# A change to a kernel

A Trainium2 kernel in raw Bass. Each change is traced through the code before it is run; then its result is given, and at the end why.

## The inputs

From the reference program:

~~~python
D_MODEL = 1024
BATCH = 1
SEQ = 512
DEPTH = 2
N_A_LAYERS = DEPTH // 2
N_B_LAYERS = DEPTH - N_A_LAYERS
FOX_HEADS = 16
FOX_HEAD_DIM = D_MODEL // FOX_HEADS
FOX_WIDTH = FOX_HEADS * FOX_HEAD_DIM
FOX_IN_COLS = 3 * FOX_WIDTH + FOX_HEADS
MLA_HEADS = 8
QK_NOPE_DIM = 128
QK_ROPE_DIM = 64
V_HEAD_DIM = 128
Q_LORA_RANK = 384
KV_LORA_RANK = 256
ROPE_BASE = 10000.0
D_FF = 4 * D_MODEL
Q_BLOCK = 128
EPS = 1e-6
DEPTH_2 = 1
N_BRANCH = 4
MIX = D_MODEL // 4
ML_HEADS = 4
ML_DH = MIX // ML_HEADS
ML_CHUNK = 64
GLA_HEADS = 4
GLA_DH = MIX // GLA_HEADS
GLA_RANK = 16
GLA_TAU = 16.0
GLA_CHUNK = 16
CONF_WIDTH = 31
SC_WIDTH = 3
FFN_WIDTH = 3
FFN_HIDDEN = ((8 * D_MODEL // 3 + 255) // 256) * 256
IN_WIDTH = sum(w for _, w in IN_SPLITS)
_drawn_inputs = setup_inputs
def setup_inputs(seed=0):
    out = dict(first_inputs(seed))
    for name, value in second_inputs(seed + 1).items():
        if name != "x":
            out[name + "_2"] = value
    return out
def setup_inputs(seed=0):
    import zlib
    import numpy as np
    out = dict(_drawn_inputs(seed))
    spreads = {}
    factors = {'norm_mix_g': 3.139,
     'kv_norm_g': 8.0,
     'mla_kv_a_norm_g': 7.94,
     'mla_q_a_norm_g': 8.0,
     'tm_post_g_2': 3.706,
     'cm_pre_g_2': 2.943,
     'cm_post_g_2': 4.022,
     'ml_i_bias_2': 64.0,
     'ml_f_bias_2': 51.592,
     'ml_norm_g_2': 8.0,
     'gla_a_bias_2': 6.506,
     'gla_norm_g_2': 8.0,
     'conf_dw_b_2': 8.0,
     'conf_ln_g_2': 8.0,
     'conf_ln_b_2': 44.5,
     'conf_out_b_2': 30.17,
     'merge_gate_b_2': 8.0}
    for name, (base, spread) in spreads.items():
        noise = np.random.default_rng([zlib.crc32(name.encode()), seed]).standard_normal(out[name].shape)
        drawn = base * np.exp(spread * noise) if base else spread * noise
        out[name] = __import__('jax').numpy.asarray(drawn.astype(out[name].dtype))
    for name, factor in factors.items():
        out[name] = (out[name] * factor).astype(out[name].dtype)
    return out
~~~

## The kernel

This version passes the check below. Parts that the changes do not touch are left out, as marked.

~~~python
from contextlib import ExitStack
import numpy as np
import concourse.bass as bass
from concourse import mybir
F32 = mybir.dt.float32
F32R = mybir.dt.float32r
BF16 = mybir.dt.bfloat16
I32 = mybir.dt.int32
ACT = mybir.ActivationFunctionType
ALU = mybir.AluOpType
AX_X = mybir.AxisListType.X
P = 128
T = 512
D = 1024
KT = D // P
PANEL = KT * P
QB = T // P
# ... lines 18 to 29 left out
QKT = Q_RANK // P
# ... lines 31 to 37 left out
DH = MIX // HEADS
# ... lines 39 to 45 left out
HID = ((8 * D // 3 + 255) // 256) * 256
# ... lines 47 to 55 left out
RUNS = (
    ("qkv", 3 * FOX_PAIRS), ("fox_out", KT), ("ff_a", 2 * FF_CHUNKS * KT), ("low", QKT + KVKT + 1),
    ("mla", 2 * MLA_HEADS), ("mla_out", KT), ("ff_b", 2 * FF_CHUNKS * KT), ("mix_in", N_MIX_IN),
    ("merge", (BRANCHES + 1) * KT), ("w_o", KT), ("ffn2", 2 * HID_T + 3 * KT),
)
PANEL0, at = {}, 0
for _name, _n in RUNS:
# ... lines 63 to 69 stand in the diff
LAST = 4
HALVES = [slice(h * T // 2, (h + 1) * T // 2) for h in range(2)]
FF_ORDER = (("u", 0), ("u", 1), ("d", 0), ("u", 2), ("d", 1), ("u", 3), ("d", 2), ("d", 3))
FFN2_ORDER = (("u", 0), ("u", 1), ("d", 0), ("u", 2), ("d", 1), ("d", 2))
VEC_COLS = (
# ... lines 75 to 79 left out
    ("fox_bf", 1), ("ml_bi", 1), ("ml_bf", 1), ("eps", 1), ("eps2", 1), ("one", 1),
)
VEC, at = {}, 0
# ... lines 83 to 86 left out
def panels(w):
    k, n = w.shape
    return w.reshape(k // P, P, n // P, P).transpose(2, 1, 0, 3).reshape(-1)
def one_panel(w):
    k, n = w.shape
    return w.reshape(k // P, P, n).transpose(1, 0, 2).reshape(-1)
def lay_out(i):
# ... lines 94 to 102 left out
    def ffn(layer):
        up, down = f["ffn_w_up"][layer], f["ffn_w_down"][layer]
# ... lines 105 to 110 left out
    s.append(panels(np.concatenate([w, swapped], axis=1)))
# ... lines 112 to 122 left out
    at = 8 * MIX + 2 * HEADS
# ... lines 124 to 130 left out
    for half in range(2):
        s.append(one_panel(narrow[half * D // 2:(half + 1) * D // 2]))
    gla = np.concatenate([gla[:, 3 * MIX:], gla[:, :3 * MIX]], axis=1)
    for part in (conf, sc, ml, gla):
        s.append(panels(part))
    def gate_panels(j):
        for b in range(BRANCHES):
            s.append(one_panel(gate[:, b * D + j * P:b * D + (j + 1) * P]))
    gate_panels(0)
    for j in range(KT):
        cols = slice(j * P, (j + 1) * P)
        if j + 1 < KT:
            gate_panels(j + 1)
        branch = [f[n][0][:, cols] for n in ("w_ml_out_2", "w_gla_out_2", "w_conf_out_2", "w_sc_out_2")]
# ... lines 145 to 155 stand in the diff
                s.append(panels(up[:, j * P:(j + 1) * P]))
                s.append(panels(up[:, HID + j * P:HID + (j + 1) * P]))
        else:
            s.append(panels(down[first[c] * P:first[c + 1] * P]))
    out["wstream"] = np.concatenate(s)
    out["wsmall"] = one_panel(w_f).reshape(P, -1)
    out["ada"] = np.ascontiguousarray(f["ada_w_2"][0].T)
    out["gla_a2"] = np.ascontiguousarray(f["gla_w_a2_2"][0])
    out["cvec"] = np.ascontiguousarray(f["c_2"])
    out["xT"] = np.ascontiguousarray(f["x"][0].T.reshape(KT, P, T).transpose(1, 0, 2)).reshape(P, KT * T)
    v = np.zeros((P, N_VEC), np.float32)
    def put(name, x):
        x = np.asarray(x).reshape(-1)
# ... lines 169 to 205 left out
class Steps:
    def __init__(self, sem):
        self.sem, self.count, self.moved = sem, 0, 0
    def mark(self, ins):
        ins.then_inc(self.sem, 1)
        self.count += 1
        return self.moved + self.count
# ... lines 213 to 219 left out
def program(nc, d, out, crow):
    with ExitStack() as ctx:
        def sb(name, shape, dt=F32):
            return ctx.enter_context(nc.sbuf_tensor(name, shape, dt))
        def sem(name):
            return ctx.enter_context(nc.semaphore(name))
        x = sb("x", [P, KT, T])
        b_hi = [sb(f"b_hi{i}", [P, KT, T], F32R) for i in range(3)]
        with nc.sbuf_tensor("early", [P, KT, T], F32) as early:
# ... lines 229 to 235 left out
        ident = sb("ident", [P, P])
        mask_q = sb("mask_q", [P, P])
        ident_b, mask_b = sb("ident_b", [P, P], BF16), sb("mask_b", [P, P], BF16)
        mean_sq = sb("mean_sq", [P, P])
        small = sb("small", [P, 64])
# ... lines 241 to 243 left out
        bank = [ctx.enter_context(nc.psum_tensor(f"bank{i}", [P, T], F32)) for i in range(8)]
        acc = bank[0:2]
        s_bank = bank[2:5]
        t_bank = bank[5:7]
        c_bank = bank[7]
        def ar(i, n=1):
            return arena[:, i:i + n, :].rearrange("p a t -> p (a t)")
        def col(name, k=0):
            return vec[:, VEC[name] + k:VEC[name] + k + 1]
        rstd, ssum = ar(0), ar(2)
        sq = [ar(3), ar(4)]
        eps = col("eps")
# ... lines 256 to 324 left out
        early_gate = [early[:, i, :] for i in range(EARLY)]
# ... lines 326 to 332 left out
        def gate_at(j, m, b):
            return early_gate[BRANCHES * j + b] if isinstance(j, int) and j < 2 else gate[m][b]
# ... lines 335 to 343 stand in the diff
        up_bank = acc + s_bank[0:2]
        last_bank = acc + s_bank[0:2]
# ... lines 346 to 349 left out
        rmin, rsum, rinv = small[:, 0:8], small[:, 8:16], small[:, 16:24]
        P_AT = [P * i * (i + 1) // 2 for i in range(QB)]
        FOX_PARTS = (((3, 0),), ((2, 0), (0, 3 * P)), ((1, 0),))
        TURNS = ((0,), (1, 3), (2,))
        T_AT = [0, P * QB, 2 * P * QB, P * (2 * QB - 1)]
# ... lines 355 to 362 left out
        prep_hi, prep_lo = sem("prep_hi"), sem("prep_lo")
        norm_sum, norm_rstd, root_ln = sem("norm_sum"), sem("norm_rstd"), sem("root_ln")
# ... lines 365 to 380 left out
        u_out, u_sum, xu_sum, mix_mean = (sem(n) for n in ("u_out", "u_sum", "xu_sum", "mix_mean"))
        x_sq, x_sum, res_sq, res_sum, gain_step = (sem(n) for n in ("x_sq", "x_sum", "res_sq", "res_sum", "gain_step"))
# ... lines 383 to 397 left out
        gw_set, gs_ready, gs_read, kd_turned, kd_read = (
            sem(n) for n in ("gw_set", "gs_ready", "gs_read", "kd_turned", "kd_read"))
# ... lines 400 to 405 stand in the diff
        N_CONST2 = 6
        TILES = {name: n for name, n in RUNS}
        TILES["mla"], TILES["merge"] = 4 * MLA_HEADS, 2 * BRANCHES * KT
        TILE0, before = {}, 0
        for name, _ in RUNS:
            TILE0[name] = before
            before += TILES[name]
        FREE0 = dict(TILE0, w_o=TILE0["mix_in"], ffn2=TILE0["mix_in"] + KT)
# ... lines 414 to 416 left out
        PREP0 = {"fox": 0, "ff_a": KT, "mla": 2 * KT, "cq": 3 * KT, "ckv": 3 * KT + QKT,
# ... lines 418 to 421 left out
        NORM = {"fox": 0, "ff_a": 1, "mla": 2, "cq": 3, "ckv": 4, "ff_b": 5, "x2": 6,
# ... lines 423 to 425 left out
        FFN2_STEPS, first = [], 0
# ... lines 427 to 436 left out
        def _(sp):
# ... lines 438 to 449 left out
            sp.dma_start(ident[:], d["ident"]).then_inc(const_in, 16)
# ... lines 451 to 495 left out
        def _(pool):
            pool.memset(fz[1], 1.0).then_inc(ones_set, 1)
            pool.memset(mean_sq[:], 1.0 / D).then_inc(ones_set, 1)
# ... lines 499 to 516 left out
            pool.wait_ge(hid_lo, HID0["ffn2"])
# ... lines 518 to 525 left out
                pool.memset(conf_pad[:, i * CONF_PAD:i * CONF_PAD + CONF_W - 1], 0.0).then_inc(pads_set, 1)
                pool.memset(sc_pad[:, i * SC_PAD:i * SC_PAD + SC_W - 1], 0.0).then_inc(pads_set, 1)
# ... lines 528 to 533 stand in the diff
                for k in range(n):
                    if before_k is not None:
# ... lines 536 to 542 left out
            def panel_ready(g):
                pe.wait_ge(w_lo_done, g + 1)
# ... lines 545 to 547 left out
            def tile(g, t, slot, buf, n=KT, before_k=None, free=None):
                panel_ready(g)
                bank_free(t if free is None else free)
                products(acc[slot][:], slot, n, lambda k: b_hi[buf][:, k, :],
                         lambda k: b_lo[buf][:, k, :], 0, P, before_k=before_k).then_inc(mm_done, 1)
            def begin(run, p, buf, k0, k1):
# ... lines 554 to 556 left out
                for k in range(k0, k1):
# ... lines 558 to 562 left out
                    last = nc.tensor.matmul(dst, wlo, b_hi[buf][:, k, :], start=False, stop=(k == KT - 1),
                                            skip_group_check=True)
                if k1 == KT:
                    last.then_inc(mm_done, 1)
            def segment(run, first, n, buf, lead=None, before_k=None, depth=KT, begun=False):
                g0, t0, f0 = PANEL0[run] + first, TILE0[run] + first, FREE0[run] + first
# ... lines 569 to 578 left out
            def ready_k(base):
                return lambda k: pe.wait_ge(prep_lo, base + k + 1)
            def sum_squares(norm, prepared, squares=ssum):
                pe.wait_ge(prep_lo, prepared)
                if norm == "fox":
                    pe.wait_ge(ones_set, 2)
                else:
                    pe.wait_ge(norm_rstd, NORM[norm])
                    pe.wait_ge(ctx_lo, CTX0["mla"] + (MLA_HEADS if NORM[norm] >= NORM["ff_b"] else 0))
                nc.tensor.matmul(c_bank[:], mean_sq[:], squares, start=True, stop=True).then_inc(norm_sum, 1)
            def logits(n, m):
                for u, rows in enumerate(((3,), (2,), (1, 0))):
                    if not (isinstance(n, int) and n == 0):
                        pe.wait_ge(p_exp, 3 * n + (u - 2))
                    for qb in rows:
# ... lines 594 to 597 left out
                        nc.tensor.matmul(dst, qa[m][0][:, q], ka[m][0][:, 0:w], start=(qb != 0), stop=False,
                                         skip_group_check=True)
                        nc.tensor.matmul(dst, qa[m][1][:, q], k_rope[:, 0:w], start=False, stop=False,
                                         skip_group_check=True)
# ... lines 602 to 637 left out
            def forget_gates():
                pe.wait_ge(const_in, 16 * N_CONST)
                pe.wait_ge(ws_lo_done, 1)
                for k in range(KT):
                    hi, lo = ws_hi[:, k * FOX_HEADS:(k + 1) * FOX_HEADS], ws_lo[:, k * FOX_HEADS:(k + 1) * FOX_HEADS]
                    dst = s_bank[0][0:FOX_HEADS, :]
                    nc.tensor.matmul(dst, hi, b_hi[0][:, k, :], start=(k == 0), stop=False)
                    nc.tensor.matmul(dst, hi, b_lo[0][:, k, :], start=False, stop=False)
                    last = nc.tensor.matmul(dst, lo, b_hi[0][:, k, :], start=False, stop=(k == KT - 1))
                last.then_inc(f_mm, 1)
# ... lines 648 to 662 left out
            def pair_context(a, vm, c_end):
                pe.wait_ge(t_free, c_end)
                for kb in range(QB):
                    w = T - P * kb
                    for h in range(2):
                        rows = slice(FOX_DH * h, FOX_DH * (h + 1))
                        last = nc.tensor.matmul(c_bank[rows, P * kb:T],
                                                v_tok[vm][:, P * kb + FOX_DH * h:P * kb + FOX_DH * (h + 1)],
                                                probs_t[h][:, T_AT[kb]:T_AT[kb] + w], start=(kb == 0), stop=(kb == QB - 1),
                                                skip_group_check=True)
# ... lines 673 to 757 left out
            g0, t0 = PANEL0["low"], TILE0["low"]
# ... lines 759 to 826 left out
            for f in range(KT):
# ... lines 828 to 834 left out
                last = nc.tensor.matmul(s_bank[2][:], narrow_hi[half][:, n], b_lo[0][:, f, :], start=False, stop=(f == KT - 1),
                                        skip_group_check=True)
                if f % (KT // 2) == KT // 2 - 1:
                    last.then_inc(mm_done, 1)
                last = nc.tensor.matmul(acc[0][:], early_hi[0][:, w], b_lo[0][:, f, :], start=False, stop=(f == KT - 1),
                                        skip_group_check=True)
# ... lines 841 to 902 left out
            def floors(c):
                pe.wait_ge(den_abs, c + 1)
                pe.wait_ge(row_em, 1)
                for m in range(2):
                    rows = slice(DH * m, DH * (m + 1))
                    at = P * (2 * c + m)
                    last = nc.tensor.matmul(head_bank[1 - m][rows, :], sel[:, at:at + DH], row_b, start=True, stop=True,
                                            skip_group_check=True)
# ... lines 911 to 947 left out
            g0, t0 = PANEL0["merge"], TILE0["merge"]
# ... lines 949 to 1059 left out
                merge_tile(2 * jj, 0)
                merge_tile(2 * jj + 1, 1)
# ... lines 1062 to 1076 stand in the diff
                    nc.tensor.matmul(up_bank[p][:], early_hi[p][:, w], b_hi[0][:, f, :], start=(f == 0), stop=False,
                                     skip_group_check=True)
                    nc.tensor.matmul(up_bank[p][:], early_lo[p][:, w], b_hi[0][:, f, :], start=False, stop=False,
                                     skip_group_check=True)
                def third(p, f):
                    ins = nc.tensor.matmul(up_bank[p][:], early_hi[p][:, f * P:(f + 1) * P], b_lo[0][:, f, :], start=False,
                                           stop=(f == KT - 1), skip_group_check=True)
                    if f == KT - 1:
                        ins.then_inc(mm_done, 1)
# ... lines 1086 to 1097 left out
                for s in range(2):
                    panel_ready(g0 + EARLY_W + s)
                    pe.wait_ge(acc_free, f0 + s + 1)
                    products(acc[s][:], s, KT, lambda k: b_hi[0][:, k, :], lambda k: b_lo[0][:, k, :], 0, P).then_inc(mm_done, 1)
                with pe.Fori(EARLY_W // 2 + 1, FFN2_CHUNKS[0]) as half:
                    for s in range(2):
                        tile(2 * half + (g0 + s), 2 * half + (TILE0["ffn2"] + s), s, 0, free=2 * half + (f0 + s))
# ... lines 1105 to 1113 left out
            def last_tile(p, h, lead=None):
# ... lines 1115 to 1122 left out
                for k in range(n):
# ... lines 1124 to 1129 left out
                    ins = nc.tensor.matmul(dst, last_lo[p][:, w], hi, start=False, stop=(k == n - 1))
                ins.then_inc(mm_done, 1)
            def last_sum(h):
                at = HALVES[h]
                pe.wait_ge(half_sum, (LAST - 1) * (h + 1))
                if h == 0:
                    pe.wait_ge(norm_rstd, NORM["ffn_y"])
                nc.tensor.matmul(c_bank[:, at], mean_sq[:], ssum[:, at], start=True, stop=False)
                pe.wait_ge(half_sq, LAST * (h + 1))
                nc.tensor.matmul(c_bank[:, at], mean_sq[:], sq[(LAST - 1) % 2][:, at], start=False, stop=True)\
                    .then_inc(norm_sum, 1)
# ... lines 1141 to 1146 left out
        def _(act):
            def split(half, slot, width, used, to=None):
                act.wait_ge(w_in[slot], 16 * half + 16)
                if used is not None:
                    act.wait_ge(mm_done, used)
                to = w_hi[slot][:, 0:width] if to is None else to
                nc.scalar.activation(to, w_raw[slot][:, 0:width], ACT.Copy).then_inc(w_hi_done, 1)
# ... lines 1154 to 1183 left out
            def prepare(np, src, tile_free, k, s, gain, dst, width=D):
# ... lines 1185 to 1188 left out
                for buf, at, g in zip(dst[0], dst[1], gain):
                    g_col = vec[:, bass.ds(k + VEC[g], 1)]
                    act.activation(b_hi[buf][:, bass.ds(k + at, 1), :].rearrange("p a t -> p (a t)"), src, ACT.Copy,
                                   scale=g_col)
# ... lines 1193 to 1198 left out
            def inverse_root(dst, mean, bias, done):
                act.wait_ge(root_ln, roots.mark(act.activation(dst, mean, ACT.Ln, bias=bias)))
                act.activation(dst, dst, ACT.Exp, scale=-0.5).then_inc(done, 1)
            def root(norm, dst=rstd, bias=eps):
                act.wait_ge(norm_sum, NORM[norm] + 1)
                inverse_root(dst, c_bank[:], bias, norm_rstd)
# ... lines 1205 to 1210 left out
            for k in range(KT):
                if k % (KT // X_PARTS) == 0:
                    act.wait_ge(x_in[k // (KT // X_PARTS)], 16)
                act.activation(b_hi[0][:, k, :], x[:, k, :], ACT.Copy, scale=col("mix_g0", k)).then_inc(prep_hi, 1)
                if k == 0:
                    act.wait_ge(w_first, 16)
                    act.activation(w_hi[0][:, 0:PANEL // 2], w_raw[0][:, 0:PANEL // 2], ACT.Copy).then_inc(first_hi, 1)
                if k == 1:
                    act.wait_ge(w_in[0], 16)
                    act.activation(w_hi[0][:, PANEL // 2:PANEL], w_raw[0][:, PANEL // 2:PANEL], ACT.Copy).then_inc(w_hi_done, 1)
            act.wait_ge(vec_in, 16)
            act.wait_ge(const_in, 16 * N_CONST)
            act.activation(ws_hi, ws_raw, ACT.Copy).then_inc(ws_hi_done, 1)
            for k in range(KT):
                if k >= 2:
                    act.wait_ge(start_sum, k - 1)
                act.activation(sq[k % 2], x[:, k, :], ACT.Square).then_inc(start_sq, 1)
# ... lines 1228 to 1241 left out
            def read_probs(n, m, c, par):
                if not (isinstance(n, int) and n < 2):
                    act.wait_ge(pv_done, n - 1)
                for u, (at, w) in enumerate(((0, T), (T, T), (2 * T, T // 2))):
                    act.wait_ge(t_ready, c + (u + 1))
                    act.activation(probs_t[m][:, at:at + w], t_bank[(par + u) % 2][:, 0:w], ACT.Copy).then_inc(t_free, 1)
            def read_values(m, c, par):
                act.wait_ge(t_ready, c + 1)
                act.activation(v_tok[m], t_bank[par][:], ACT.Copy).then_inc(t_free, 1)
# ... lines 1251 to 1262 left out
            def read_pair(a, units, c, bank):
                for i, (h, u) in enumerate(units):
# ... lines 1265 to 1268 left out
                    act.activation(probs_t[h][:, at:at + w], t_bank[(bank + i) % 2][:, 0:w], ACT.Copy).then_inc(t_free, 1)
            def fox_step(pp, m, attend=True, late=True):
# ... lines 1271 to 1273 left out
                def split_next(i):
                    split(3 * pp + (3 * m + i) // 2, (m + i) % 2, PANEL,
                          3 * p + (i - 1))
# ... lines 1277 to 1287 stand in the diff
                    read_values(o, c + 2 if late else 0, o if late else 0)
                    pair_exponentials(p - 1, o, 0)
                    split_next(2)
                if late:
                    read_pair(p - 2, ((1, 1), (1, 2)), c + 3, m)
                if attend:
# ... lines 1294 to 1296 left out
                if attend:
                    split_next(3)
# ... lines 1299 to 1322 left out
            def ffn(run, hid, before, norm, last_mid):
                for i, (what, c) in enumerate(FF_ORDER):
                    t0 = TILE0[run] + i * KT
                    def square(j, s, t0=t0, c=c):
# ... lines 1327 to 1332 left out
                        act.activation(b_hi[hid[c % 2]][:, bass.ds(j, 1), :].rearrange("p a t -> p (a t)"), ff_s[s],
                                       ACT.Copy).then_inc(sq_hi, 1)
# ... lines 1335 to 1341 left out
            def start(norm):
                root(norm)
                if norm == "ff_b":
# ... lines 1345 to 1347 left out
                    act.activation(final_w[:], final_w[:], ACT.Ln, bias=eps).then_inc(gain_step, 1)
                    act.wait_ge(gain_step, 2)
                    act.activation(final_w[:], final_w[:], ACT.Exp, scale=0.5).then_inc(gain_step, 1)
# ... lines 1351 to 1507 left out
            def denominators(c):
# ... lines 1509 to 1513 left out
                for m in range(2):
                    own_rows, sums = slice(DH * m, DH * (m + 1)), slice(DH * (1 - m), DH * (2 - m))
# ... lines 1516 to 1571 left out
            def keys_read(c):
                act.wait_ge(kd_turned, c + 1)
                act.activation(gla_b[c], s_bank[2][:], ACT.Copy).then_inc(kd_read, 1)
# ... lines 1575 to 1586 left out
            def gate_kept(n):
                act.wait_ge(mm_done, t0 + n + 1)
                j, b = n // BRANCHES, n % BRANCHES
                act.activation(early_gate[n], s_bank[n % 2][:], ACT.Identity, bias=col("gate_b", b * KT + j)).then_inc(gate_early, 1)
# ... lines 1591 to 1625 left out
            def gate_of(j, m, b):
                early = isinstance(j, int) and j < 2
                bank = s_bank[(BRANCHES * j + b) % 2] if early else gate_bank[b]
                act.wait_ge(mm_done, 8 * j + (t0 + b - 3))
                if not early:
# ... lines 1631 to 1633 left out
            def merged_high(j, m):
                act.wait_ge(merge_out, j + 1)
# ... lines 1636 to 1642 stand in the diff
                act.wait_ge(x_done, KT)
                act.activation(sq_x[m], x_tile(k), ACT.Square).then_inc(res_sq, 1)
            def merge_tile(j, jj, m):
                for p, used in enumerate((-8, -4, -3, -2, -1)):
                    i = 5 * m + p - 1
                    split(5 * jj + (half0 + i // 2), i % 2, PANEL, 8 * j + (t0 + used))
# ... lines 1649 to 1662 left out
            w_o_split(0, TILE0["w_o"] - BRANCHES)
            merged_high(KT - 2, 0)
            ready_root()
            def mixed(j):
                s, gain = j % 2, mod[:, 2 * KT + j:2 * KT + j + 1]
                act.wait_ge(prep_lo, j + (PREP0["mix_y"] - 1))
                act.wait_ge(mm_done, j + (TILE0["w_o"] + 1))
                act.activation(sq[s], acc[s][:], ACT.Square).then_inc(prep_hi, 1)
                act.activation(ar(y_at + j), acc[s][:], ACT.Copy, scale=gain).then_inc(u_out, 1)
                if j >= 2:
# ... lines 1673 to 1679 stand in the diff
            merged_high(KT - 1, 1)
            for k in range(KT - 2, KT):
                x_squares(k, k % 2)
# ... lines 1683 to 1708 stand in the diff
                    act.preload_act_table_set("silu_and_others")
            lead0 = lead1 = nothing
            for what, c, first in FFN2_STEPS:
                n, f0 = FFN2_CHUNKS[c], FREE0["ffn2"] + first
                hid_buf, hid0 = b_hi[1 + c % 2], HID0["ffn2"] + HID_AT[c]
                half0, t0 = (PANEL0["ffn2"] + first) // 2, TILE0["ffn2"] + first
                if what == "u":
                    def tap(j, is_v, t0=t0, hid_j=hid0 - HID0["ffn2"], last=2 * HID_T, bank=acc):
                        act.wait_ge(mm_done, 2 * j + (t0 + is_v + 1))
                        w_at = VEC["ffn_w"] + 2 * last + is_v * HID_T + hid_j
                        if not (isinstance(j, int) and j == 0 and hid_j == 0):
                            act.wait_ge(hid_lo if is_v else hid_out, j + (hid_j + (HID0["ffn2"] if is_v else 0)))
                        act.activation(hid_v if is_v else hid_a, bank[is_v][:], ACT.Copy,
                                       scale=vec[:, bass.ds(j + w_at, 1)]).then_inc(tap_last, 1)
# ... lines 1723 to 1770 left out
            def last_squares(p, h):
# ... lines 1772 to 1775 left out
                elif h == 0:
                    act.wait_ge(prep_lo, PREP0["ffn_y"] + KT - LAST - 1 + p)
# ... lines 1778 to 1796 left out
        def _(dve):
            steps = Steps(dve_step)
            def own(ins):
                dve.wait_ge(dve_step, steps.mark(ins))
            def split(half, slot, width=PANEL, early=None):
                dve.wait_ge(w_hi_done, 2 * half + (slot + 1))
                lo, hi = (w_lo[slot][:, 0:width], w_hi[slot][:, 0:width]) if early is None else early
                dve.tensor_tensor(lo, w_raw[slot][:, 0:width], hi.bitcast(F32), ALU.subtract).then_inc(w_lo_done, 1)
# ... lines 1805 to 1854 left out
            def root_set(norm):
                dve.wait_ge(norm_rstd, NORM[norm] + 1)
# ... lines 1857 to 1882 left out
            dve.tensor_tensor(ws_lo, ws_raw, ws_hi.bitcast(F32), ALU.subtract).then_inc(ws_lo_done, 1)
            for k in range(KT):
# ... lines 1885 to 1887 left out
                dve.tensor_tensor(ssum, ssum, sq[k % 2], ALU.add).then_inc(start_sum, 1)
# ... lines 1889 to 1911 left out
            def forget_gates():
                dve.wait_ge(f_mm, 1)
                z, s, a = fz[2], fz[3], fz[0]
                own(dve.tensor_tensor(s, s_bank[0][0:FOX_HEADS, :], rstd[0:FOX_HEADS, :], ALU.mult))
                own(dve.tensor_scalar(z, s, col("fox_bf")[0:FOX_HEADS, :], None, ALU.add))
                dve.scalar_tensor_tensor(s, z, -1.0, z, ALU.mult, ALU.max).then_inc(f_abs, 1)
            def sum_forget_gates():
                z, s, a = fz[2], fz[3], fz[0]
                dve.wait_ge(f_ln, 2)
                dve.wait_ge(ones_set, 2)
                own(dve.scalar_tensor_tensor(a, z, 0.0, s, ALU.min, ALU.subtract))
                dve.tensor_tensor_scan(z, fz[1], a, 0.0, ALU.mult, ALU.add).then_inc(f_cum, 1)
            def pair_rows(dst, t, slot, scale):
                dve.wait_ge(mm_done, t + 1)
                dve.scalar_tensor_tensor(dst, acc[slot][:], scale, rstd, ALU.mult, ALU.mult).then_inc(acc_free, 1)
            def pair_minima(a, m, part):
                for h in range(2):
# ... lines 1929 to 1931 left out
                    for qb, at in FOX_PARTS[part]:
                        w, c = P * (qb + 1), 4 * h + qb
                        last = dve.tensor_tensor_reduce(out=pair_probs[m][h][:, P_AT[qb]:P_AT[qb] + w], in0=src[:, at:at + w],
                                                        in1=c_row[m][h][:, 0:w], scale=1.0, scalar=3.0e38, op0=ALU.add,
                                                        op1=ALU.min, accum_out=rmin[:, c:c + 1])
                    last.then_inc(row_min, 1)
            def pair_normalise(a, m, h):
                dve.wait_ge(p_exp, 6 * a + (h + 5))
                own(dve.reciprocal(rinv[:, 4 * h:4 * h + 4], rsum[:, 4 * h:4 * h + 4]))
                for qb in range(QB):
# ... lines 1942 to 1944 left out
            def fox_step(pp, m, attend=True, late=True):
                p = 2 * pp + m
                if attend:
# ... lines 1948 to 1958 stand in the diff
                    dve.wait_ge(crow_in[1 - m], 32 * pp + 32 * m)
# ... lines 1960 to 1962 left out
                if attend:
# ... lines 1964 to 1967 left out
                if attend:
# ... lines 1969 to 1971 left out
                dve.wait_ge(mm_done, 3 * p + 3)
# ... lines 1973 to 1980 stand in the diff
                steps.enter(pp - 1, 4)
                fox_step(pp, 0)
                fox_step(pp, 1)
            steps.leave(FOX_PAIRS // 2 - 1)
# ... lines 1985 to 2007 left out
            def ffn(run, hid, evac, post, norm, last_post, beside):
                for i, (what, c) in enumerate(FF_ORDER):
                    t0 = TILE0[run] + i * KT
                    def relu(j, s, t0=t0, c=c):
# ... lines 2012 to 2015 left out
                        dve.scalar_tensor_tensor(ff_t[s], acc[s][:], 0.0, rstd, ALU.max, ALU.mult).then_inc(acc_free, 1)
                    def low(j, s, c=c):
                        n = j + (HID0[run] + c * KT)
                        dve.wait_ge(sq_hi, n + 1)
                        dve.tensor_tensor(b_tile(b_lo[hid[c % 2]], j), ff_s[s],
                                          b_tile(b_hi[hid[c % 2]], j).bitcast(F32), ALU.subtract).then_inc(hid_lo, 1)
# ... lines 2022 to 2166 left out
            def normed(n0, k, scale, row):
                if n0 + k >= 4:
                    dve.wait_ge(h_lo, n0 + k - 3)
                dve.scalar_tensor_tensor(mod_t[k % 4], x[:, k, :], mod[:, scale * KT + k:scale * KT + k + 1], row, ALU.mult, ALU.mult)\
                   .then_inc(h_tmp, 1)
# ... lines 2172 to 2205 left out
            def short(i):
# ... lines 2207 to 2211 left out
                for tap in range(1, SC_W):
                    ins = dve.scalar_tensor_tensor(sc_u[i], sc_pad[:, at + tap:at + tap + T], col("sc_w", 2 * tap + i),
# ... lines 2214 to 2304 left out
            def panels(first, last):
                for i in range(first, last):
                    split(half0 + i // 2, i % 2)
                    if i in beside:
                        beside[i]()
# ... lines 2310 to 2379 left out
            def branches(j, m):
                for b in range(BRANCHES):
# ... lines 2382 to 2385 left out
                    if b == 2:
                        bias = vec[:, bass.ds(j + VEC["conf_out_b"], 1)]
                        ins = dve.scalar_tensor_tensor(g, branch_bank[b][:], bias, g, ALU.add, ALU.mult)
                    else:
                        ins = dve.tensor_tensor(g, branch_bank[b][:], g, ALU.mult)
                    ins.then_inc(branch_read, 1)
# ... lines 2392 to 2400 left out
                dve.tensor_tensor(merged[m], merged[m], gate_at(j, m, 3), ALU.add).then_inc(merge_out, 1)
            def merged_low(j, m):
                dve.wait_ge(merge_hi, j + 1)
                dve.tensor_tensor(b_tile(b_lo[2], j), merged[m], b_tile(b_hi[2], j).bitcast(F32), ALU.subtract)\
                   .then_inc(merge_lo, 1)
            def x_sums(k, m):
                dve.wait_ge(res_sq, k + 1)
                if isinstance(k, int) and k == 0:
                    dve.tensor_copy(ssum_x, sq_x[m]).then_inc(res_sum, 1)
                else:
                    dve.wait_ge(res_sum, k)
                    dve.tensor_tensor(ssum_x, ssum_x, sq_x[m], ALU.add).then_inc(res_sum, 1)
# ... lines 2413 to 2424 left out
            with dve.Fori(2, KT // 2) as jj:
                steps.enter(jj - 2, 4)
                merge_tile(2 * jj, jj, 0)
                merge_tile(2 * jj + 1, jj, 1)
# ... lines 2429 to 2435 stand in the diff
            def keep(t0):
                def evac(j, s):
                    dve.wait_ge(mm_done, j + (t0 + 1))
                    dve.tensor_copy(y_tile(j), acc[s][:]).then_inc(acc_free, 1)
                return evac
            def mixed_sums(j):
                s = j % 2
# ... lines 2443 to 2450 stand in the diff
                product = steps.mark(dve.tensor_tensor(x_u, x[:, j, :], ar(y_at + j), ALU.mult))
                dve.wait_ge(acc_free, j + (FREE0["w_o"] + 1))
                into(ssum_u, sq_u[s]).then_inc(u_sum, 1)
# ... lines 2454 to 2460 stand in the diff
            merged_low(KT - 1, 1)
            for k in range(KT - 2, KT):
                x_sums(k, k % 2)
# ... lines 2464 to 2480 stand in the diff
            split(up0 + 2, 0)
# ... lines 2482 to 2505 stand in the diff
                    to_add[k + 2] = added(k + 2)
# ... lines 2507 to 2511 left out
            for what, c, first in FFN2_STEPS:
                n, f0 = FFN2_CHUNKS[c], FREE0["ffn2"] + first
                half0, t0 = (PANEL0["ffn2"] + first) // 2, TILE0["ffn2"] + first
                if what == "u":
                    def taps(j, is_v, f0=f0, hid_j=HID_AT[c], bank=acc):
                        dst = hid_v if is_v else hid_a
                        dve.wait_ge(tap_last, 2 * j + (2 * hid_j + is_v + 1))
                        for tap in (1, 0):
                            back = FFN_W - 1 - tap
                            w = vec[:, bass.ds(j + (VEC["ffn_w"] + tap * 2 * HID_T + is_v * HID_T + hid_j), 1)]
                            ins = dve.scalar_tensor_tensor(dst[:, back:T], bank[is_v][:, 0:T - back], w, dst[:, back:T],
# ... lines 2523 to 2525 left out
                        ins.then_inc(acc_free, 1)
# ... lines 2527 to 2566 left out
                else:
                    def add_to_y(j, s, t0=t0):
                        dve.wait_ge(mm_done, j + (t0 + 1))
                        dve.tensor_tensor(y_tile(j), acc[s][:], y_tile(j), ALU.add).then_inc(acc_free, 1)
# ... lines 2571 to 2647 left out
~~~

## The check

Each version is built for the chip and then run in the instruction-level simulator with its race detector on. The run must end, and the outputs must be finite and agree with the reference within bounds. A version can fail by a data race, a semaphore race, a deadlock, NaN or inf, wrong values, a read of memory that it has not written, or a refusal by the build. The simulator fills memory that was never written with NaN and refuses most reads of bytes that still belong to an earlier tile.

## Change 1, to the kernel above

~~~diff
--- before.py
+++ after.py
@@ -63,7 +63,9 @@
     PANEL0[_name] = at
     at += _n
 N_PANELS = at
-W_O_AT, EARLY_AT = (0, 1, 2, 3, 6, 7, 10, 11), (4, 5, 8, 9)
+EARLY_W = 4
+PANEL0["ffn2"] -= EARLY_W
+N_PANELS -= EARLY_W
 Q_COLS = QKT * (NOPE + 2 * ROPE)
 KV_COLS = KVKT * (NOPE + VDIM)
 FFN2_CHUNKS = (8, 8, HID_T - 16)
@@ -145,11 +147,11 @@
         s.append(one_panel(np.concatenate(branch, axis=0)))
     up, down = f["ffn_w_up_2"][0], f["ffn_w_down_2"][0]
     first = np.cumsum((0,) + FFN2_CHUNKS)
-    begun = len(EARLY_AT) // 2
-    mixed = {at: f["w_o_2"][0][:, j * P:(j + 1) * P] for j, at in enumerate(W_O_AT)}
-    mixed.update({at: up[:, (p % 2) * HID + p // 2 * P:(p % 2) * HID + (p // 2 + 1) * P] for p, at in enumerate(EARLY_AT)})
-    for at in range(len(mixed)):
-        s.append(panels(mixed[at]))
+    s.append(panels(f["w_o_2"][0]))
+    begun = EARLY_W // 2
+    out["wearly"] = np.concatenate(
+        [one_panel(up[:, (p % 2) * HID + p // 2 * P:(p % 2) * HID + (p // 2 + 1) * P]).reshape(P, PANEL) for p in range(EARLY_W)],
+        axis=1)
     for what, c in FFN2_ORDER:
         if what == "u":
             for j in range(first[c] if c else begun, first[c + 1]):
@@ -335,9 +337,12 @@
         y_at = 16
         sq_u, sq_x, x_u = [ar(24), ar(25)], [ar(26), ar(27)], ar(7)
         ssum_u, ssum_xu, ssum_x = ar(28), ar(29), ar(30)
-        cm_mean, rstd_cm = ar(1), ar(31)
-        mean_bank = t_bank + [s_bank[2]]
-        EARLY_W = 4
+        mean_bank = t_bank[0]
+        mean_yy, mean_uu, mean_xu, mean_xx = (mean_bank[:, QB * i:QB * (i + 1)] for i in range(4))
+        tok_s, tok_m, tok_cm = (small[:, QB * i:QB * (i + 1)] for i in range(3))
+        ones, diag = ar(5)[:, 0:P], [ar(12), ar(13)]
+        row_s, row_cm = t_bank[1], s_bank[2]
+        early_raw = [ar(8 + 2 * p, 2) for p in range(EARLY_W)]
         early_hi, early_lo = ([b[1][:, 2 * p:2 * p + 2, :].rearrange("p a t -> p (a t)") for p in range(EARLY_W)]
                               for b in (b_hi, b_lo))
         narrow_hi, narrow_lo = ([e[1][:, h * PANEL // 2:(h + 1) * PANEL // 2] for h in range(2)] for e in (early_hi, early_lo))
@@ -400,6 +405,8 @@
         gu_ready, gu_read, g_state, g_out = (sem(n) for n in ("gu_ready", "gu_read", "g_state", "g_out"))
         gate_early, gate_done, branch_read, merge_out, merge_hi, merge_lo = (
             sem(n) for n in ("gate_early", "gate_done", "branch_read", "merge_out", "merge_hi", "merge_lo"))
+        early_in, early_hi_done, early_lo_done = sem("early_in"), sem("early_hi_done"), sem("early_lo_done")
+        ones_done, diag_done, row_done = sem("ones_done"), sem("diag_done"), sem("row_done")
         y_half, half_sq, half_sum = sem("y_half"), sem("half_sq"), sem("half_sum")
         tap_last, hid_silu, hid_out, hid_hi = (sem(n) for n in ("tap_last", "hid_silu", "hid_out", "hid_hi"))
         N_CONST = 3
@@ -528,6 +535,11 @@
             pool.wait_ge(head_h, 2)
             for w in gla_w:
                 pool.memset(w, 0.0).then_inc(gw_set, 1)
+            for p in range(EARLY_W):
+                pool.wait_ge(merge_out, KT - 1 + p // 2)
+                pool.dma_start(early_raw[p], d["wearly"][:, p * PANEL:(p + 1) * PANEL]).then_inc(early_in, 16)
+            pool.wait_ge(merge_lo, KT - 1)
+            pool.memset(ones, 1.0).then_inc(ones_done, 1)
         @block.tensor
         def _(pe):
             def products(dst, slot, n, rhs_hi, rhs_lo, at, step, width=P, before_k=None):
@@ -1062,15 +1074,30 @@
             branch_tiles(KT - 1, 1)
             pe.wait_ge(branch_read, BRANCHES * (KT - 1) + 1)
             for j in range(KT):
-                tile(PANEL0["w_o"] + W_O_AT[j], TILE0["w_o"] + j, j % 2, 2,
+                tile(PANEL0["w_o"] + j, TILE0["w_o"] + j, j % 2, 2,
                      before_k=(lambda k: pe.wait_ge(merge_lo, k + 1)) if j == 0 else None, free=FREE0["w_o"] + j)
-            sum_squares("mix_y", PREP0["mix_y"] + KT)
-            for i, (sums, src) in enumerate(((u_sum, ssum_u), (xu_sum, ssum_xu), (res_sum, ssum_x))):
+            def token_means(dst, src, first=False, more=False):
+                for b in range(QB):
+                    ins = nc.tensor.matmul(dst[:, b:b + 1], src[:, b * P:(b + 1) * P], mean_sq[:, 0:1],
+                                           start=first and b == 0, stop=not more, skip_group_check=True)
+                return ins
+            pe.wait_ge(prep_lo, PREP0["mix_y"] + KT - 1)
+            token_means(mean_yy, ssum, first=True, more=True)
+            pe.wait_ge(prep_hi, PREP0["mix_y"] + KT)
+            token_means(mean_yy, sq[(KT - 1) % 2]).then_inc(norm_sum, 1)
+            for sums, dst, src in ((u_sum, mean_uu, ssum_u), (xu_sum, mean_xu, ssum_xu), (res_sum, mean_xx, ssum_x)):
                 pe.wait_ge(sums, KT)
-                nc.tensor.matmul(mean_bank[i][:], mean_sq[:], src, start=True, stop=True).then_inc(mix_mean, 1)
+                token_means(dst, src).then_inc(mix_mean, 1)
+            pe.wait_ge(ones_done, 1)
+            for i, row in enumerate((row_s, row_cm)):
+                for b in range(QB):
+                    pe.wait_ge(diag_done, QB * i + b + 1)
+                    ins = nc.tensor.matmul(row[:, b * P:(b + 1) * P], ones, diag[i][:, b * P:(b + 1) * P], start=(b == 0),
+                                           stop=True, skip_group_check=True)
+                ins.then_inc(row_done, 1)
             def first_hidden():
                 g0, f0 = PANEL0["ffn2"], FREE0["ffn2"]
-                panel_ready(g0 + EARLY_W - 1)
+                pe.wait_ge(early_lo_done, EARLY_W)
                 bank_free(f0 + 1)
                 def two(p, f):
                     w = slice(f * P, (f + 1) * P)
@@ -1277,11 +1304,11 @@
                 if attend:
                     split_next(1)
                 else:
-                    split_next(3)
                     act.wait_ge(f_abs, 1)
                     act.activation(fz[0], fz[3], ACT.Exp, scale=-1.0).then_inc(f_ln, 1)
                     act.wait_ge(f_ln, 1)
                     act.activation(fz[3], fz[0], ACT.Ln, bias=col("one")[0:FOX_HEADS, :]).then_inc(f_ln, 1)
+                    split_next(3)
                 if late:
                     read_pair(p - 2, ((0, 2), (1, 0)), c, o)
                 if attend:
@@ -1636,7 +1663,7 @@
                 act.activation(b_hi[2][:, bass.ds(j, 1), :].rearrange("p a t -> p (a t)"), merged[m], ACT.Copy)\
                    .then_inc(merge_hi, 1)
             def w_o_split(j, used):
-                split((PANEL0["w_o"] + W_O_AT[j]) // 2, j % 2, PANEL, used)
+                split((PANEL0["w_o"] + j) // 2, j % 2, PANEL, used)
             def x_squares(k, m):
                 if not (isinstance(k, int) and k < 2):
                     act.wait_ge(res_sum, k - 1)
@@ -1673,7 +1700,11 @@
                     act.wait_ge(u_sum, j - 1)
                 act.activation(sq_u[s], acc[s][:], ACT.Square, scale=gain).then_inc(acc_free, 1)
             def early_split(p):
-                split((PANEL0["w_o"] + EARLY_AT[p]) // 2, p % 2, PANEL, None, early_hi[p])
+                act.wait_ge(early_in, 16 * EARLY_W)
+                act.activation(early_hi[p], early_raw[p], ACT.Copy).then_inc(early_hi_done, 1)
+            def to_diagonal(i, tok):
+                for b in range(QB):
+                    act.activation(diag[i][:, b * P:(b + 1) * P], ident[:], ACT.Copy, scale=tok[:, b:b + 1]).then_inc(diag_done, 1)
             t0 = TILE0["w_o"]
             up0 = PANEL0["ffn2"] // 2
             w_o_split(1, t0)
@@ -1683,26 +1714,32 @@
             w_o_split(2, t0 + 1)
             mixed(0)
             w_o_split(3, t0 + 2)
+            mixed(1)
             early_split(0)
-            mixed(1)
-            early_split(1)
             w_o_split(4, t0 + 3)
             mixed(2)
+            early_split(1)
             w_o_split(5, t0 + 4)
+            mixed(3)
             early_split(2)
-            mixed(3)
-            early_split(3)
             w_o_split(6, t0 + 5)
             mixed(4)
+            early_split(3)
             w_o_split(7, t0 + 6)
             mixed(5)
             mixed(6)
             split(up0 + 2, 0, PANEL, t0 + 7)
             mixed(7)
-            root("mix_y")
+            act.wait_ge(early_lo_done, EARLY_W)
+            act.wait_ge(norm_sum, NORM["mix_y"] + 1)
+            inverse_root(tok_s, mean_yy, eps, norm_rstd)
+            act.wait_ge(norm_rstd, NORM["mix_y"] + 1)
+            to_diagonal(0, tok_s)
             split(up0 + 2, 1, PANEL, t0 + 8)
             act.wait_ge(norm_sum, NORM["cm"] + 1)
-            inverse_root(rstd_cm, cm_mean, eps, norm_rstd)
+            inverse_root(tok_cm, tok_m, eps, norm_rstd)
+            act.wait_ge(norm_rstd, NORM["cm"] + 1)
+            to_diagonal(1, tok_cm)
             for k in range(KT):
                 shifted(KT, k, 3)
                 if k == 2:
@@ -1948,11 +1985,12 @@
                     split(3 * pp + (3 * m + 1) // 2, 1 - m)
                 else:
                     root_set("fox")
+                    forget_gates()
                 pair_rows(fq[m], 3 * p, m, -FOX_SCALE)
                 if not attend:
                     clear()
+                    sum_forget_gates()
                     split(3 * pp + (3 * m + 3) // 2, 1 - m)
-                    forget_gates()
                 if late:
                     dve.wait_ge(t_ready, 7 * p - 13)
                 if attend:
@@ -1973,8 +2011,6 @@
                 if attend:
                     dve.wait_ge(t_ready, 7 * p - 8 if late else 1)
                 dve.tensor_tensor(v_t, acc[m][:], rstd, ALU.mult).then_inc(acc_free, 1)
-                if not attend:
-                    sum_forget_gates()
             fox_step(0, 0, attend=False, late=False)
             fox_step(0, 1, late=False)
             with dve.Fori(1, FOX_PAIRS // 2) as pp:
@@ -2429,7 +2465,7 @@
             steps.leave(KT // 2 - 2)
             split(half0 + (5 * KT - 1) // 2, 1)
             def w_o_split(j):
-                split((PANEL0["w_o"] + W_O_AT[j]) // 2, j % 2)
+                split((PANEL0["w_o"] + j) // 2, j % 2)
             branches(KT - 2, 0)
             w_o_split(0)
             merged_low(KT - 2, 0)
@@ -2443,8 +2479,9 @@
                 def into(sums, src):
                     return dve.tensor_tensor(sums, sums, src, ALU.add) if j else dve.tensor_copy(sums, src)
                 dve.wait_ge(prep_hi, j + (PREP0["mix_y"] + 1))
-                dve.wait_ge(prep_lo, j + PREP0["mix_y"])
-                into(ssum, sq[s]).then_inc(prep_lo, 1)
+                if j < KT - 1:
+                    dve.wait_ge(prep_lo, j + PREP0["mix_y"])
+                    into(ssum, sq[s]).then_inc(prep_lo, 1)
                 dve.wait_ge(u_out, j + 1)
                 if j:
                     dve.wait_ge(xu_sum, j)
@@ -2454,7 +2491,8 @@
                 dve.wait_ge(dve_step, product)
                 into(ssum_xu, x_u).then_inc(xu_sum, 1)
             def early_split(p):
-                split((PANEL0["w_o"] + EARLY_AT[p]) // 2, p % 2, early=(early_lo[p], early_hi[p]))
+                dve.wait_ge(early_hi_done, p + 1)
+                dve.tensor_tensor(early_lo[p], early_raw[p], early_hi[p].bitcast(F32), ALU.subtract).then_inc(early_lo_done, 1)
             up0 = PANEL0["ffn2"] // 2
             branches(KT - 1, 1)
             w_o_split(1)
@@ -2464,17 +2502,17 @@
             w_o_split(2)
             mixed_sums(0)
             w_o_split(3)
+            mixed_sums(1)
             early_split(0)
-            mixed_sums(1)
-            early_split(1)
             w_o_split(4)
             mixed_sums(2)
+            early_split(1)
             w_o_split(5)
+            mixed_sums(3)
             early_split(2)
-            mixed_sums(3)
-            early_split(3)
             w_o_split(6)
             mixed_sums(4)
+            early_split(3)
             w_o_split(7)
             mixed_sums(5)
             mixed_sums(6)
@@ -2482,24 +2520,26 @@
             mixed_sums(7)
             root_set("mix_y")
             dve.wait_ge(mix_mean, 1)
-            own(dve.tensor_tensor(cm_mean, mean_bank[0][:], rstd, ALU.mult))
+            dve.tensor_tensor(tok_m, mean_uu, tok_s, ALU.mult).then_inc(prep_lo, 1)
             dve.wait_ge(mix_mean, 2)
-            own(dve.scalar_tensor_tensor(cm_mean, mean_bank[1][:], 2.0, cm_mean, ALU.mult, ALU.add))
-            own(dve.tensor_tensor(cm_mean, cm_mean, rstd, ALU.mult))
+            dve.wait_ge(prep_lo, PREP0["mix_y"] + KT)
+            own(dve.scalar_tensor_tensor(tok_m, mean_xu, 2.0, tok_m, ALU.mult, ALU.add))
+            own(dve.tensor_tensor(tok_m, tok_m, tok_s, ALU.mult))
             dve.wait_ge(mix_mean, 3)
-            own(dve.tensor_tensor(cm_mean, mean_bank[2][:], cm_mean, ALU.add))
-            dve.tensor_scalar(cm_mean, cm_mean, 0.0, None, ALU.max).then_inc(norm_sum, 1)
+            own(dve.tensor_tensor(tok_m, mean_xx, tok_m, ALU.add))
+            dve.tensor_scalar(tok_m, tok_m, 0.0, None, ALU.max).then_inc(norm_sum, 1)
             def added(k):
-                return steps.mark(dve.tensor_tensor(ar(y_at + k), ar(y_at + k), rstd, ALU.mult))
+                return steps.mark(dve.tensor_tensor(ar(y_at + k), ar(y_at + k), row_s[:], ALU.mult))
             def x_new(k):
                 dve.wait_ge(dve_step, to_add[k])
                 dve.tensor_tensor(x[:, k, :], x[:, k, :], ar(y_at + k), ALU.add).then_inc(x_done, 1)
             def normed_new(k):
                 dve.wait_ge(x_done, KT + k + 1)
-                normed(KT, k, 4, rstd_cm)
+                normed(KT, k, 4, row_cm[:])
+            dve.wait_ge(row_done, 1)
             to_add = {k: added(k) for k in range(2)}
             x_new(0)
-            root_set("cm")
+            dve.wait_ge(row_done, 2)
             for k in range(KT):
                 normed_new(k)
                 if k + 2 < KT:
~~~

### Trace

1. Hunks in order.
- `EARLY_W = 4`; `PANEL0["ffn2"]` and `N_PANELS` drop by 4.
- Host layout: `w_o` becomes eight consecutive panels, and the four early up panels go to `wearly`.
- Views: `mean_bank` is `t_bank[0]` with four 4-column parts; `tok_s`, `tok_m`, `tok_cm` lie in `small`; `ones` is `ar(5)`, `diag` is `ar(12), ar(13)`, `early_raw` is `ar(8..15)`; the rows are `t_bank[1]` and `s_bank[2]`.
- Six semaphores are added.
- Pool: four DMAs and one memset.
- PE: `token_means`, the row matmuls, and a new wait in `first_hidden`.
- ACT: the Fox softplus moves before `split_next(3)`; early splits read `early_raw`; roots act on [P,4]; diagonals are built.
- DVE: the forget gates move earlier, the last `ssum` add goes, the mean chain shrinks, and consumers read rows from PSUM.

2. Panel numbering. Let W = `PANEL0["w_o"]`. The old `ffn2` base was W+8 and its first ordinary panel W+12. The new base is W+4, and `g0 + EARLY_W` is W+8, directly after eight `w_o` panels. `split(up0 + 2, 0)` is half (W+4)/2+2, panel W+8. `panels(w_o)` puts column block j at panel j. The numbering agrees, and early splits no longer increment `w_hi_done` or `w_lo_done`.

3. Slot reuse. `w_o_split(3, t0 + 2)` overwrites slot 1 after tile 1, whose count is t0+2. `w_o_split(7, t0 + 6)` follows tile 5. `split(up0 + 2, 0, PANEL, t0 + 7)` follows tile 6, and slot 1 with t0+8 follows tile 7. All are exact.

4. `wearly`. Each part is `one_panel` of [1024,128], shape (128,8,128), reshaped to [128,1024]. `first_hidden` uses columns `f*P:(f+1)*P`, the same order. Destination `ar(8+2p, 2)` is 1024 fp32. Shapes match.

5. Does the DMA overwrite live arena data? The waits are `merge_out` 7,7,8,8, so `ar(8..11)` follows j=6 and `ar(12..15)` follows j=7. That suits gate buffers of m=0 and m=1, but the line assigning `gate` is left out. `ones` waits for `merge_lo` 7, which suits a `merged[0]` at `ar(5)`; that line is also left out. Nothing printed contradicts either placement.

6. Early semaphore. Four DMAs add 64 to `early_in`, and ACT waits for `16 * EARLY_W`. The Trainium skill's DMA page warns that shared counts can be filled by another transfer; only the full total is used, so all four have landed. DVE waits `early_hi_done` p+1, and PE waits `early_lo_done` 4. Pool depends only on `merge_out` and `merge_lo`, which never depend on the early panels, so no cycle forms.

7. Does `diag` overwrite `early_raw[2]` = `ar(12), ar(13)` too soon? ACT executes `act.wait_ge(early_lo_done, EARLY_W)` before `to_diagonal`, after DVE has read all four. That closes it.

8. `prep_lo` count. `mixed_sums` 0 to 6 give seven increments; PE waits for `+ KT - 1` = 7. The eighth is on `tok_m = mean_uu * tok_s`, and DVE waits for `+ KT` before rereading `tok_m`. Later bases remain valid. ACT's `mixed(7)` wants PREP0+6, which is supplied. The missing square is added by PE from `sq[1]` after `prep_hi` reaches +8.

9. Accumulation bits. Only `mean_yy` column 0 uses `start=True`, clearing the whole bank's bits. Columns 1 to 3 have clear bits and overwrite. The second pass adds onto columns 0 to 3. `mean_uu`, `mean_xu`, `mean_xx` are columns 4 to 15, still clear, so they overwrite. No second start touches the bank. The row banks likewise start at b=0 and fill disjoint blocks.

10. Arithmetic. `src[:, b*P:(b+1)*P]` as stationary and `mean_sq[:, 0:1]` as moving give [128 tokens,1], sum/D. The diagonal is ident scaled by `tok[:, b]`; `ones` transposed times it gives value n in column n on every partition. `row_s` and `row_cm` hold what `rstd` and `rstd_cm` held. The mean is ((uu·s + 2xu)·s + xx), as before.

11. Operands. Each DVE instruction has one PSUM tensor: `mean_*` with `tok_*`, `row_s` with `ar`, `row_cm` with `x`. PE reads only SBUF. Pool touches `ar(5)` and `ar(8..15)`, not PSUM. All PSUM writes are fp32.

12. Same-engine order. `tok_s` is waited through `norm_rstd` before ACT reads it as scale. The middle DVE steps use `own`, the last increments `norm_sum`. `tok_cm` is waited by `NORM["cm"] + 1`. Each row block waits its own `diag_done` 1 to 8; DVE waits `row_done` 1 then 2. Each increment has one producer engine at a time; `norm_sum` passes from PE to DVE only after `norm_rstd`.

13. Bank sharing. After `norm_sum`, ACT reads `mean_yy` while PE, waiting only for `u_sum`, may write `mean_uu` in the same bank. Likewise DVE can read `mean_uu` while PE writes `mean_xu`. Bytes are disjoint, but the Trainium skill's PSUM page makes bank × quadrant the unit of collision. Is there a semaphore between them? None in the printed lines. In time, PE's second pass follows `prep_hi` 8, whereas `u_sum` 8 needs `u_out`, `acc_free` and another 512-column DVE operation; overlap is possible and not certain. In the passing code `last_sum(1)` writes the other half of `c_bank` with no `norm_rstd` wait, which may be the same kind of sharing, though the ACT order there is left out. This stays open as the principal risk.

14. Fox start. DVE now does `root_set`, `forget_gates` (waits `f_mm` 1), `pair_rows(fq)`, `clear`, `sum_forget_gates` (waits `f_ln` 2), then the panel 3 split. ACT handles `f_abs` before `split_next(3)`, matching: DVE raises `f_abs` before needing `f_ln` or panel 3. A cycle arises only if PE's `forget_gates` stands behind a tile needing `acc_free` 1, such as tile 2 in `acc[0]`. That call's position is left out. PE's own waits there are `const_in` and `ws_lo_done`, both raised earlier. `fz` accesses keep their `own` waits, and the total of marks is unchanged.

15. Lifetimes. Before PE writes `t_bank[0]`, `prep_lo` +7 implies DVE has passed `branches(KT - 1, 1)`. `up_bank` is `acc` and `s_bank[0:2]`, so it avoids both row banks. `tok_*` occupy columns 0 to 11 of `small`, formerly `rmin`/`rsum`.

16. Weighing. Counts, bits, layout and values all agree. The riskiest new access is ACT's read of `mean_yy` beside PE's write of `mean_uu`; no line orders it, only disjoint columns and a likely time gap separate them. Next is the unseen PE position of `forget_gates`. The forecast is a pass, with a PSUM bank conflict as the leading alternative.

Verdict before the run: it passes the check (chance of passing: 64 in 100).

### Result

The version failed with a data race.

~~~text
PsumBankConflict: PSUM bank conflict (core 0): PE WRITE(bank5) and the earlier Activation READ(bank5) both use PSUM bank 5, partitions 0-31, and nothing orders them: the earlier instruction is Activation instruction #924 and engine PE is only synchronized with Activation instructions through #923.
Prior Instruction I-9069 : ACT Activation wait:S[norm_sum]>=9 out=[dt.float32@small_set:[[64, 128], [1, 4]]] in=[dt.float32@bank5_set:[[512, 128], [1, 4]], dt.float32@vec_set+388:[[391, 128], [1, 1]], 1, 0] func=ActivationFunctionType.Ln  update:S[root_ln]++1
Current Instruction I-5564 :  PE Matmult wait:S[u_sum]>=8 out=[dt.float32@bank5_set+4:[[512, 128], [1, 1]]] in=[dt.float32@mean_sq_set:[[128, 128], [1, 1]], dt.float32@arena_set+14336:[[16384, 128], [1, 128]]] start_tensor_calc=False stop_tensor_calc=True tile_size=(128, 128) tile_position=(0, 0) 
~~~

## Trying a fix

Step 13 found it: Activation #924 is the `Ln` reading `mean_yy`; PE's Matmult writes `mean_uu` in bank5, waiting only for `u_sum` 8. PE must wait for that root's `norm_rstd`. DVE's `mean_uu` and `mean_xu` reads share the slip; they must wait for `mix_mean` 3.

~~~diff
--- before.py
+++ after.py
@@ -1086,4 +1086,5 @@
             pe.wait_ge(prep_hi, PREP0["mix_y"] + KT)
             token_means(mean_yy, sq[(KT - 1) % 2]).then_inc(norm_sum, 1)
+            pe.wait_ge(norm_rstd, NORM["mix_y"] + 1)
             for sums, dst, src in ((u_sum, mean_uu, ssum_u), (xu_sum, mean_xu, ssum_xu), (res_sum, mean_xx, ssum_x)):
                 pe.wait_ge(sums, KT)
@@ -2520,5 +2521,5 @@
             mixed_sums(7)
             root_set("mix_y")
-            dve.wait_ge(mix_mean, 1)
+            dve.wait_ge(mix_mean, 3)
             dve.tensor_tensor(tok_m, mean_uu, tok_s, ALU.mult).then_inc(prep_lo, 1)
             dve.wait_ge(mix_mean, 2)
~~~

The `Exp` that raises `norm_rstd` follows the waited `Ln`, so PE's later writes come after that read. With `mix_mean` at 3, all writes to the bank precede DVE's first read. No cycle appears: the three sums and the root need neither new wait. No count or allocation changes. A later hidden fault, likely in reuse of `small` or the arena, is the remaining risk; a pass is favoured. Chance of passing: 82 in 100.

The patched version passed the check.

The run shows the reported conflict gone and no other fault behind it; by the code, the PE wait orders that pair and the DVE wait orders DVE's reads. The version was not run on a chip. The patch cures by order. It gives up the overlap of PE's remaining means with ACT's root and with DVE's first mean steps. DVE's waits for `mix_mean` 2 and, later, 3 are now redundant. Returning `mean_yy` to `c_bank` would also part the reported pair, but the first matmul of `mean_uu` would then need `start=True`, and DVE's reads would still need their wait; this was not run. Neither wait was tested alone.

## Why change 1 failed

The deciding rule is in both the message and the Trainium skill's PSUM page: the unit is bank and quadrant, so disjoint columns do not help. Before the change, `sum_squares` put the `mix_y` mean in `c_bank`, and `mean_bank = t_bank + [s_bank[2]]` gave each other mean its own bank, so the same waits were enough.

A run on the chip could go wrong: the page gives error 1004 and wrong reads when such accesses overlap. Whether they overlap depends on timing, for ACT's read as for DVE's read of `mean_uu` beside PE's write of `mean_xu`.

The trace in hindsight. Step 13 found the reported pair and wrote "None in the printed lines" about a semaphore, which already met the checker's condition. It then weighed elapsed time: "overlap is possible and not certain". Step 16 leaned on "disjoint columns and a likely time gap". Neither is an order.

Step 13 also counted too much as a gap. It started from `prep_hi` 8, but ACT reaches the Ln only after all of `mixed(7)`, including the `acc_free` that the eighth `u_sum` needs, so little more than the DVE add lies between. For the `mean_uu` and `mean_xu` pair the trace gave no time gap, and the code assures none: the eighth `xu_sum`, raised in `mixed_sums(7)`, lets PE write `mean_xu`, and DVE then waits only for ACT's root and `mix_mean` 1 before its read. Step 13 also did not name DVE's read of `mean_xu` beside PE's write of `mean_xx`.

Step 13 drew comfort from `last_sum(1)` as well. Its ACT order is not printed, so it supports nothing. The nearer comparison was the removed code, with its separate banks.

Step 14's open Fox question is not a shown fault: the patch leaves that code alone, and the patched version passed.

To carry over. When a change packs results from several PSUM banks into one, check, for any two accesses by different engines to one bank and quadrant, reads against reads included, that the later one is ordered by a semaphore raised by the earlier one or after its completion. Disjoint columns and an expected delay do not order the pair.
